# A change to a kernel

A Trainium2 kernel in Tile. Each change is traced through the code before it is run; then its result is given, and at the end why.

## The inputs

From the reference program:

~~~python
D_MODEL = 2048
BATCH = 1
SEQ = 1024
DEPTH = 1
D_MIX = D_MODEL
D_GMLP = D_MIX // 2
D_LRU = D_MIX - D_GMLP
CHUNK = 128
GMLP_HEAD_DIM = 128
N_GMLP_HEADS = D_GMLP // GMLP_HEAD_DIM
LRU_BLOCK = 128
N_LRU_BLOCKS = D_LRU // LRU_BLOCK
CONV_WIDTH = 4
LRU_C = 8.0
D_PLE = 256
EPS = 1e-6
D_IN_PROJ = 3 * D_GMLP + 2 * D_LRU
kernel_name = "hymba_gmlp_rglru_sandwich_ple"
_first_inputs = setup_inputs
_narrow_inputs = setup_inputs
~~~

The reference program's inputs, by name, type and shape:

~~~text
x: float32 [1, 1024, 2048]
p: float32 [1, 1, 1024, 256]
pre_g: float32 [1, 2048]
w_in: float32 [1, 2048, 5120]
gmlp_ln_g: float32 [1, 1024]
gmlp_ln_b: float32 [1, 1024]
gmlp_ws: float32 [1, 8, 128, 128]
gmlp_bs: float32 [1, 8, 128]
conv_w: float32 [1, 4, 1, 1024]
conv_b: float32 [1, 1024]
w_a: float32 [1, 8, 128, 128]
b_a: float32 [1, 8, 128]
w_x: float32 [1, 8, 128, 128]
b_x: float32 [1, 8, 128]
lam: float32 [1, 1024]
gmlp_out_g: float32 [1, 1024]
lru_out_g: float32 [1, 1024]
w_out: float32 [1, 2048, 2048]
post_g: float32 [1, 2048]
w_pe: float32 [1, 256, 2048]
w_pg: float32 [1, 2048, 2048]
~~~

## The kernel

This version passes the check below. Lines that stand in the diff are not repeated here, as marked.

~~~python
from contextlib import ExitStack
import concourse.bass as bass
import concourse.tile as tile
from concourse import mybir
from concourse.masks import make_identity
from concourse._compat import with_exitstack
F32 = mybir.dt.float32
F32R = mybir.dt.float32r
AF = mybir.ActivationFunctionType
ALU = mybir.AluOpType
P = 128
T = 1024
D = 2048
NK = D // P
# ... lines 15 to 20 stand in the diff
_n = 0
for _name, _w in _COLS:
    _OFF[_name] = _n
    _n += _w
NCOL = _n
@with_exitstack
def block_kernel(ctx: ExitStack, tc: tile.TileContext, xT, pT, w_z, w_v, w_o, w_g, w_e,
                 wsT, w_ax, cols, bs, outT):
    nc = tc.nc
# ... lines 30 to 139 stand in the diff
        nc.vector.reciprocal(out=z, in_=z)
        nc.vector.tensor_tensor(out=z, in0=z, in1=y, op=ALU.mult)
        nc.vector.tensor_tensor(out=z2, in0=z, in1=z, op=ALU.mult)
        nc.vector.memset(q, 1.0 / 19.0)
        for d in (17, 15, 13, 11, 9, 7, 5, 3, 1):
            nc.vector.tensor_tensor(out=q, in0=q, in1=z2, op=ALU.mult)
            nc.vector.tensor_scalar(out=q, in0=q, scalar1=1.0 / d, scalar2=None, op0=ALU.add)
        nc.vector.tensor_tensor(out=q, in0=q, in1=z, op=ALU.mult)
        nc.vector.tensor_scalar(out=z2, in0=lam, scalar1=-1.0, scalar2=0.0, op0=ALU.mult, op1=ALU.max)
# ... lines 149 to 244 stand in the diff
            for h in range(4 * n, 4 * n + 4):
# ... lines 246 to 389 stand in the diff
    from concourse.bass_utils import run_bass_kernel_spmd
    f = {k: np.asarray(v) for k, v in inputs.items()}
    def blocks(w):
        k, n = w.shape
        return w.reshape(k // P, P, n // P, P).transpose(2, 1, 0, 3).reshape(n // P, P, k)
    w_in = f["w_in"][0]
    wz = np.concatenate([w_in[:, :1024], w_in[:, 2048:]], axis=1)
    w_out = np.concatenate([f["w_out"][0][1024:], f["w_out"][0][:1024]], axis=0)
    cols = {
        "pre_g": f["pre_g"][0].reshape(16, P).T,
        "ln_g": f["gmlp_ln_g"][0].reshape(8, P).T,
        "ln_b": f["gmlp_ln_b"][0].reshape(8, P).T,
        "conv_w": f["conv_w"][0].reshape(4, 8, P).transpose(2, 1, 0).reshape(P, 32),
        "conv_b": f["conv_b"][0].reshape(8, P).T,
        "b_a": f["b_a"][0].T,
        "b_x": f["b_x"][0].T,
        "lam": f["lam"][0].reshape(8, P).T,
        "gmlp_out_g": f["gmlp_out_g"][0].reshape(8, P).T,
        "lru_out_g": f["lru_out_g"][0].reshape(8, P).T,
        "post_g": f["post_g"][0].reshape(16, P).T,
    }
    arrays = {
        "xT": f["x"][0].T.reshape(NK, P, T),
        "pT": f["p"][0, 0].T.reshape(2, P, T),
        "w_z": blocks(wz),
        "w_v": w_in[:, 1024:2048].reshape(NK, P, 2, 512).transpose(2, 0, 1, 3),
        "w_o": blocks(w_out),
# ... lines 417 to 428 stand in the diff
    with tile.TileContext(nc) as tc:
        block_kernel(tc, *args)
    r = run_bass_kernel_spmd(nc, [arrays], core_ids=[0])
    out = r.results[0]["outT"]
    return np.ascontiguousarray(out.reshape(D, T).T).reshape(1, T, D)
~~~

## The check

Each version is built for the chip and then run in the instruction-level simulator with its race detector on. The run must end, and the outputs must be finite and agree with the reference within bounds. A version can fail by a data race, a semaphore race, a deadlock, NaN or inf, wrong values, a read of memory that it has not written, or a refusal by the build. The simulator fills memory that was never written with NaN and refuses most reads of bytes that still belong to an earlier tile. Tile gives a tile its slot at its first write; tiles of one tag take their slots in the order in which the code first writes them, while other ready work may be reordered; a deadlock over slots is found when the kernel is built. The race detector takes semaphore waits and drains, with what follows from them, as order. Queue order serves between TensorE's matmuls and transposes, except in the row-tile case below; on another engine it does not order a compute instruction's write after an earlier compute instruction's read, whatever the distance. It also counts as data races, when nothing orders them, two engines on one PSUM bank and 32-partition quadrant, reads included; two matmuls from different row tiles of one tiling mode into one bank and quadrant; and two Pool instructions in which different Q7 cores both read or both write the same 16 partitions, the cores being counted from each operand's start partition. A wait on an engine's compute instruction covers its earlier compute instructions. Most reads of SBUF or PSUM bytes last written under another tensor's name are refused, padding included.

## Change 1, to the kernel above

~~~diff
--- before.py
+++ after.py
@@ -15,6 +15,8 @@
 NH = 8
 TH = 512
 EPS = 1e-6
+N_T4 = 14
+N_PE = 3
 _COLS = [("pre_g", 16), ("ln_g", 8), ("ln_b", 8), ("conv_w", 32), ("conv_b", 8), ("b_a", 8),
          ("b_x", 8), ("lam", 8), ("gmlp_out_g", 8), ("lru_out_g", 8), ("post_g", 16)]
 _OFF = {}
@@ -30,110 +32,128 @@
     cpool = ctx.enter_context(tc.tile_pool(name="const", bufs=1))
     apool = ctx.enter_context(tc.tile_pool(name="act", bufs=NK))
     wpool = ctx.enter_context(tc.tile_pool(name="wts", bufs=1))
+    tpool = ctx.enter_context(tc.tile_pool(name="t4", bufs=N_T4))
     zp = ctx.enter_context(tc.tile_pool(name="zp", bufs=3, space=bass.MemoryType.PSUM))
     gp = ctx.enter_context(tc.tile_pool(name="gp", bufs=2, space=bass.MemoryType.PSUM))
     dpool = ctx.enter_context(tc.tile_pool(name="spill", bufs=1, space=bass.MemoryType.DRAM))
-    y_d = [dpool.tile([P, T], F32, name=f"y_d{i}") for i in range(NK)]
-    m_d = [dpool.tile([P, T], F32, name=f"m_d{i}") for i in range(NH)]
+    y_d = [dpool.tile([P, T], F32, name=f"y_d{i}") for i in range(NH)]
     o_d = [dpool.tile([P, T], F32, name=f"o_d{i}") for i in range(NK)]
     cv = cpool.tile([P, NCOL], F32, name="cv")
     ones = cpool.tile([P, P], F32, name="ones")
+    ones_r = cpool.tile([P, P], F32R, name="ones_r")
     ident = cpool.tile([P, P], F32, name="ident")
     def col(name, i):
         o = _OFF[name] + i
         return cv[:, o:o + 1]
-    def load_w(src):
-        raw = wpool.tile([P, 512], F32, tag="raw", bufs=3, name="w_raw")
+    def t4(name, dtype=F32, shape=(P, T)):
+        return tpool.tile(list(shape), dtype, tag="t4", name=name)
+    HALF = [slice(0, TH), slice(TH, T)]
+    def split(hi, lo, src, scale=None):
+        if scale is None:
+            nc.scalar.activation(out=hi, in_=src, func=AF.Copy)
+            nc.vector.tensor_tensor(out=lo, in0=src, in1=hi.bitcast(F32), op=ALU.subtract)
+        else:
+            nc.scalar.activation(out=hi, in_=src, func=AF.Copy, scale=scale)
+            nc.vector.scalar_tensor_tensor(out=lo, in0=src, scalar=scale, in1=hi.bitcast(F32),
+                                           op0=ALU.mult, op1=ALU.subtract)
+    def load_w(src, n=512):
+        raw = wpool.tile([P, n], F32, tag="raw", bufs=3, name="w_raw")
         nc.sync.dma_start(out=raw, in_=src)
-        hl = wpool.tile([P, 2, 512], F32R, tag="hl", bufs=6, name="w_hl")
-        nc.scalar.activation(out=hl[:, 0], in_=raw, func=AF.Copy)
-        nc.vector.tensor_tensor(out=hl[:, 1], in0=raw, in1=hl[:, 0].bitcast(F32), op=ALU.subtract)
+        hl = wpool.tile([P, 2, n], F32R, tag="hl", bufs=6, name="w_hl")
+        split(hl[:, 0], hl[:, 1], raw)
         return hl
-    def split_act(src, scale, name):
-        a = apool.tile([P, 2, T], F32R, tag="act", name=name)
-        if scale is None:
-            nc.scalar.activation(out=a[:, 0], in_=src, func=AF.Copy)
-            nc.vector.tensor_tensor(out=a[:, 1], in0=src, in1=a[:, 0].bitcast(F32), op=ALU.subtract)
-        else:
-            nc.scalar.activation(out=a[:, 0], in_=src, func=AF.Copy, scale=scale)
-            nc.vector.scalar_tensor_tensor(out=a[:, 1], in0=src, scalar=scale,
-                                           in1=a[:, 0].bitcast(F32), op0=ALU.mult, op1=ALU.subtract)
-        return a
-    def mm6(ps, hl, j, a, first, last):
+    def act_tile(name):
+        return apool.tile([P, 2, T], F32R, tag="act", name=name)
+    def mms(ps, hl, j, a, first, last, halves=(0, 1)):
         wh, wl = hl[:, 0, j * P:(j + 1) * P], hl[:, 1, j * P:(j + 1) * P]
-        for h in range(2):
-            s = slice(h * TH, (h + 1) * TH)
-            nc.tensor.matmul(ps[:, s], lhsT=wh, rhs=a[:, 0, s], start=first, stop=False)
-        for h in range(2):
-            s = slice(h * TH, (h + 1) * TH)
-            nc.tensor.matmul(ps[:, s], lhsT=wh, rhs=a[:, 1, s], start=False, stop=False)
-        for h in range(2):
-            s = slice(h * TH, (h + 1) * TH)
-            nc.tensor.matmul(ps[:, s], lhsT=wl, rhs=a[:, 0, s], start=False, stop=last)
-    def block(w, b, acts, n=NK):
+        for n, (w, x) in enumerate(((wh, a[0]), (wh, a[1]), (wl, a[0]))):
+            for h in halves:
+                nc.tensor.matmul(ps[:, HALF[h]], lhsT=w, rhs=x[:, HALF[h]],
+                                 start=first and n == 0, stop=last and n == 2)
+    def hl_of(a):
+        return (a[:, 0], a[:, 1])
+    def block(w, b, acts, n=NK, by_half=None):
         ps = zp.tile([P, T], F32, tag="z", name="z")
-        for c in range(0, n, 4):
-            m = min(4, n - c)
-            hl = load_w(w[b][:, c * P:(c + m) * P]) if m == 4 else load_w2(w[b])
-            for j in range(m):
-                mm6(ps, hl, j, acts[c + j], c + j == 0, c + j == n - 1)
+        hls = []
+        for h in ((0, 1),) if by_half is None else ((0,), (1,)):
+            for k in range(n):
+                c = k // 4
+                if len(hls) == c:
+                    m = min(4, n - 4 * c) * P
+                    hls.append(load_w(w[b][:, 4 * c * P:4 * c * P + m], m))
+                mms(ps, hls[c], k % 4, hl_of(acts[k]), k == 0, k == n - 1, h)
+            if by_half is not None:
+                by_half(ps, h[0])
         return ps
-    def load_w2(src):
-        raw = wpool.tile([P, 256], F32, tag="raw", bufs=3, name="w_raw")
-        nc.sync.dma_start(out=raw, in_=src)
-        hl = wpool.tile([P, 2, 256], F32R, tag="hl", bufs=6, name="w_hl")
-        nc.scalar.activation(out=hl[:, 0], in_=raw, func=AF.Copy)
-        nc.vector.tensor_tensor(out=hl[:, 1], in0=raw, in1=hl[:, 0].bitcast(F32), op=ALU.subtract)
-        return hl
-    def group(wbs, get_act, hook=None):
+    def group(wbs, get_act, hook=None, staged=0):
         pss = [zp.tile([P, T], F32, tag="z", name="z") for _ in wbs]
-        acts = [get_act(0)]
+        acts = []
+        def need(k):
+            while len(acts) < min(NK, k + 1):
+                acts.append(get_act(len(acts)))
+        need(0)
         for c in range(0, NK, 4):
             hls = [load_w(w[b][:, c * P:(c + 4) * P]) for w, b in wbs]
-            for j in range(4):
-                while len(acts) < min(NK, c + j + 3):
-                    acts.append(get_act(len(acts)))
-                for ps, hl in zip(pss, hls):
-                    mm6(ps, hl, j, acts[c + j], c + j == 0, c + j == NK - 1)
-                if hook is not None:
-                    hook(c + j)
+            for halves in ((0,), (1,)) if c < staged else ((0, 1),):
+                for k in range(c, c + 4):
+                    need(k + 2)
+                    for ps, hl in zip(pss, hls):
+                        mms(ps, hl, k - c, hl_of(acts[k]), k == 0, k == NK - 1, halves)
+                    if hook is not None and halves[-1] == 1:
+                        hook(k)
         return pss, acts
-    def rsqrt_small(dst, src, pool, n):
-        s = pool.tile([P, n], F32, tag="rs_s", name="rs_s")
+    def rsqrt_small(dst, src, n):
+        s = cpool.tile([P, n], F32, tag=f"rs_s{n}", bufs=2, name="rs_s")
         nc.scalar.activation(out=s, in_=src, func=AF.Sqrt)
         nc.vector.reciprocal(out=dst, in_=s)
         nc.vector.tensor_tensor(out=s, in0=dst, in1=dst, op=ALU.mult)
         nc.vector.tensor_tensor(out=s, in0=s, in1=src, op=ALU.mult)
         nc.vector.tensor_scalar(out=s, in0=s, scalar1=-0.5, scalar2=1.5, op0=ALU.mult, op1=ALU.add)
         nc.vector.tensor_tensor(out=dst, in0=dst, in1=s, op=ALU.mult)
-    def rms_small(acc, n, dst):
+    def rms_small(accs, n, dst):
+        m = dst.shape[1]
         ps = gp.tile([P, TH], F32, tag="g", name="g")
-        for j in range(8):
-            nc.tensor.matmul(ps[:, j:j + 1], lhsT=acc[:, j * P:(j + 1) * P], rhs=ones[:, 0:1],
-                             start=True, stop=True)
-        v = cpool.tile([P, 8], F32, tag="rms_v", name="rms_v")
-        nc.vector.tensor_scalar(out=v, in0=ps[:, 0:8], scalar1=1.0 / n, scalar2=EPS,
+        for j in range(m):
+            for i, acc in enumerate(accs):
+                nc.tensor.matmul(ps[:, j:j + 1], lhsT=acc[:, j * P:(j + 1) * P], rhs=ones[:, 0:1],
+                                 start=i == 0, stop=i == len(accs) - 1)
+        v = cpool.tile([P, m], F32, tag=f"rms_v{m}", bufs=2, name="rms_v")
+        nc.vector.tensor_scalar(out=v, in0=ps[:, 0:m], scalar1=1.0 / n, scalar2=EPS,
                                 op0=ALU.mult, op1=ALU.add)
-        rsqrt_small(dst, v, cpool, 8)
-    def spread(src, dst, pool, tag="diag", bufs=1):
-        dg = pool.tile([P, 8, P], F32, tag=tag, bufs=bufs, name="diag")
-        nc.vector.tensor_tensor(out=dg, in0=ident.unsqueeze(1).broadcast_to([P, 8, P]),
-                                in1=src.unsqueeze(2).broadcast_to([P, 8, P]), op=ALU.mult)
+        rsqrt_small(dst, v, m)
+    def spread(src):
+        hi = cpool.tile([P, 4], F32R, tag="sp_hi", bufs=2, name="sp_hi")
+        lo = cpool.tile([P, 4], F32R, tag="sp_lo", bufs=2, name="sp_lo")
+        split(hi, lo, src)
+        dg = t4("diag", F32R, (P, 2, 4, P))
+        ps = gp.tile([P, TH], F32, tag="g", name="g")
+        for i, r in enumerate((hi, lo)):
+            nc.vector.tensor_tensor(out=dg[:, i], in0=ident.unsqueeze(1).broadcast_to([P, 4, P]),
+                                    in1=r.bitcast(F32).unsqueeze(2).broadcast_to([P, 4, P]), op=ALU.mult)
+            nc.tensor.matmul(ps, lhsT=ones_r, rhs=dg[:, i].rearrange("p a b -> p (a b)"),
+                             start=i == 0, stop=i == 1)
+        return ps
+    def spread_sb(src, name):
+        dst = t4(name)
         for h in range(2):
-            ps = gp.tile([P, TH], F32, tag="g", name="g")
-            nc.tensor.matmul(ps, lhsT=ones, rhs=dg[:, 4 * h:4 * h + 4, :], start=True, stop=True)
-            nc.scalar.activation(out=dst[:, h * TH:(h + 1) * TH], in_=ps, func=AF.Copy)
+            nc.scalar.activation(out=dst[:, HALF[h]], in_=spread(src[:, 4 * h:4 * h + 4]), func=AF.Copy)
+        return dst
+    def add_sq(acc, src, tmp, first):
+        if first:
+            nc.scalar.activation(out=acc, in_=src, func=AF.Square)
+        else:
+            nc.scalar.activation(out=tmp, in_=src, func=AF.Square)
+            nc.gpsimd.tensor_tensor(out=acc, in0=acc, in1=tmp, op=ALU.add)
     nc.scalar.dma_start(out=cv, in_=cols)
     nc.vector.memset(ones, 1.0)
+    nc.vector.tensor_copy(out=ones_r, in_=ones)
     make_identity(nc, ident)
-    lam = cv[:, _OFF["lam"]:_OFF["lam"] + 8]
+    small = {n: cpool.tile([P, 8], F32, name=f"r_{n}") for n in ("x", "a", "b", "o")}
     cs = cpool.tile([P, 8], F32, name="cs")
     ncs = cpool.tile([P, 8], F32, name="ncs")
-    with tc.tile_pool(name="lamp", bufs=1) as lp:
-        y = lp.tile([P, 8], F32, name="lam_y")
-        z = lp.tile([P, 8], F32, name="lam_z")
-        z2 = lp.tile([P, 8], F32, name="lam_z2")
-        q = lp.tile([P, 8], F32, name="lam_q")
+    def softplus8():
+        lam = cv[:, _OFF["lam"]:_OFF["lam"] + 8]
+        y, z, z2, q = (cpool.tile([P, 8], F32, name=f"lam_{n}") for n in ("y", "z", "z2", "q"))
         nc.scalar.activation(out=y, in_=lam, func=AF.Abs)
         nc.scalar.activation(out=y, in_=y, func=AF.Exp, scale=-1.0)
         nc.vector.tensor_scalar(out=z, in0=y, scalar1=2.0, scalar2=None, op0=ALU.add)
@@ -149,96 +169,87 @@
         nc.vector.scalar_tensor_tensor(out=q, in0=q, scalar=2.0, in1=z2, op0=ALU.mult, op1=ALU.add)
         nc.vector.tensor_scalar(out=cs, in0=q, scalar1=8.0, scalar2=None, op0=ALU.mult)
         nc.vector.tensor_scalar(out=ncs, in0=q, scalar1=-8.0, scalar2=None, op0=ALU.mult)
-    small = {n: cpool.tile([P, 8], F32, name=f"r_{n}") for n in ("x", "a", "b", "o")}
-    rb = cpool.tile([P, T], F32, name="rb")
-    with tc.tile_pool(name="xs", bufs=1) as xs:
-        acc = xs.tile([P, T], F32, name="accx")
-        def get_x(k):
-            xr = xs.tile([P, T], F32, tag="xr", bufs=3, name="xr")
-            nc.sync.dma_start(out=xr, in_=xT[k])
-            a = split_act(xr, col("pre_g", k), "xa")
-            if k == 0:
-                nc.scalar.activation(out=acc, in_=xr, func=AF.Square)
-            else:
-                sq = xs.tile([P, T], F32, tag="sq", bufs=2, name="sq")
-                nc.scalar.activation(out=sq, in_=xr, func=AF.Square)
-                nc.gpsimd.tensor_tensor(out=acc, in0=acc, in1=sq, op=ALU.add)
-            return a
-        def x_norm(k):
-            if k == NK - 2:
-                rms_small(acc, D, small["x"])
-                spread(small["x"], rb, xs, tag="sq", bufs=2)
-        (z_xb0, z_gb0, z_xb1), xa = group([(w_z, 16), (w_z, 24), (w_z, 17)], get_x, x_norm)
-    with tc.tile_pool(name="lru", bufs=1) as lp:
-        acc = lp.tile([P, T], F32, name="accb")
-        wg_all = {}
-        def evac_xb(b, z):
-            xb = lp.tile([P, T + 3], F32, tag="xb", name="xb")
-            nc.vector.memset(xb[:, 0:3], 0.0)
-            nc.vector.tensor_tensor(out=xb[:, 3:], in0=z, in1=rb, op=ALU.mult)
-            xc = lp.tile([P, T], F32, tag="xc", name="xc")
-            cw = [col("conv_w", 4 * b + j) for j in range(4)]
-            nc.vector.tensor_scalar(out=xc, in0=xb[:, 3:], scalar1=cw[3], scalar2=col("conv_b", b),
-                                    op0=ALU.mult, op1=ALU.add)
-            for j in (2, 1, 0):
-                nc.vector.scalar_tensor_tensor(out=xc, in0=xb[:, j:j + T], scalar=cw[j], in1=xc,
-                                               op0=ALU.mult, op1=ALU.add)
-            return xc
-        def evac_gb(z):
-            g = lp.tile([P, T], F32, tag="gb", name="gb")
-            nc.vector.tensor_tensor(out=g, in0=z, in1=rb, op=ALU.mult)
-            return g
-        def lru(b, xc, g):
-            wg = lp.tile([P, 2, P], F32, tag="wg", bufs=2, name="wg")
-            nc.sync.dma_start(out=wg, in_=w_ax[b])
-            r = lp.tile([P, T], F32, tag="r", name="r")
-            i = lp.tile([P, T], F32, tag="i", name="i")
-            for n, (dst, bias) in enumerate(((r, "b_a"), (i, "b_x"))):
-                for h in range(2):
-                    s = slice(h * TH, (h + 1) * TH)
-                    ps = gp.tile([P, TH], F32, tag="g", name="g")
-                    nc.tensor.matmul(ps, lhsT=wg[:, n], rhs=xc[:, s], start=True, stop=True)
-                    nc.scalar.activation(out=dst[:, s], in_=ps, func=AF.Sigmoid, bias=col(bias, b))
-            th = lp.tile([P, T], F32, tag="th", name="th")
-            nc.scalar.activation(out=th, in_=r, func=AF.Tanh, scale=cs[:, b:b + 1])
-            nc.vector.tensor_tensor(out=i, in0=i, in1=xc, op=ALU.mult)
-            q = lp.tile([P, T], F32, tag="q", name="q")
-            nc.scalar.activation(out=q, in_=g, func=AF.Sigmoid)
-            nc.vector.tensor_tensor(out=g, in0=g, in1=q, op=ALU.mult)
-            nc.scalar.activation(out=r, in_=r, func=AF.Exp, scale=ncs[:, b:b + 1])
-            nc.scalar.activation(out=q, in_=r, func=AF.Square)
-            nc.vector.scalar_tensor_tensor(out=th, in0=q, scalar=1.0, in1=th, op0=ALU.add, op1=ALU.mult)
-            nc.scalar.activation(out=th, in_=th, func=AF.Sqrt)
-            nc.vector.memset(th[:, 0:1], 1.0)
-            nc.vector.tensor_tensor(out=i, in0=i, in1=th, op=ALU.mult)
-            nc.vector.tensor_tensor_scan(out=q, data0=r, data1=i, initial=0.0, op0=ALU.mult, op1=ALU.add)
-            nc.vector.tensor_tensor(out=q, in0=q, in1=g, op=ALU.mult)
-            nc.gpsimd.dma_start(out=y_d[b], in_=q)
-            if b == 0:
-                nc.scalar.activation(out=acc, in_=q, func=AF.Square)
-            else:
-                nc.scalar.activation(out=th, in_=q, func=AF.Square)
-                nc.gpsimd.tensor_tensor(out=acc, in0=acc, in1=th, op=ALU.add)
-        xc = evac_xb(0, z_xb0)
-        g = evac_gb(z_gb0)
-        z_xb = z_xb1
-        for b in range(NH):
-            if b > 0:
-                if b > 1:
-                    z_xb = block(w_z, 16 + b, xa)
-                z_gb = block(w_z, 24 + b, xa)
-                xc = evac_xb(b, z_xb)
-                g = evac_gb(z_gb)
-            lru(b, xc, g)
-        rms_small(acc, D // 2, small["b"])
-    with tc.tile_pool(name="vp", bufs=1) as vp:
-        ws = vp.tile([P, NH, P], F32, name="ws")
-        nc.sync.dma_start(out=ws, in_=wsT)
-        for h in range(NH):
-            nc.gpsimd.affine_select(out=ws[:, h], in_=ws[:, h], compare_op=ALU.is_ge, fill=0.0,
-                                    base=0, pattern=[[1, P]], channel_multiplier=-1)
-        mb = vp.tile([P, NH, P], F32, name="mb")
-        nc.sync.dma_start(out=mb, in_=bs.broadcast_to([P, NH * P]).rearrange("p (h t) -> p h t", h=NH))
+    accx = t4("accx")
+    rbs = []
+    def get_x(k):
+        xr = t4("xr")
+        nc.sync.dma_start(out=xr, in_=xT[k])
+        a = act_tile("xa")
+        split(a[:, 0], a[:, 1], xr, col("pre_g", k))
+        add_sq(accx, xr, xr, k == 0)
+        return a
+    def x_norm(k):
+        if k == 2:
+            softplus8()
+        if k == NK - 3:
+            rms_small([accx], D, small["x"])
+            rbs.append(spread_sb(small["x"], "rb"))
+    (z_xb0, z_gb0, z_xb1), xa = group([(w_z, 16), (w_z, 24), (w_z, 17)], get_x, x_norm)
+    rb = rbs[0]
+    accb = t4("accb")
+    def scaled(z, name):
+        t = t4(name)
+        nc.vector.tensor_tensor(out=t, in0=z, in1=rb, op=ALU.mult)
+        return t
+    def conv(b, xb):
+        xc = t4("xc")
+        cw = [col("conv_w", 4 * b + j) for j in range(4)]
+        nc.vector.tensor_scalar(out=xc, in0=xb, scalar1=cw[3], scalar2=col("conv_b", b),
+                                op0=ALU.mult, op1=ALU.add)
+        for j in (2, 1, 0):
+            n = 3 - j
+            nc.vector.scalar_tensor_tensor(out=xc[:, n:], in0=xb[:, :T - n], scalar=cw[j],
+                                           in1=xc[:, n:], op0=ALU.mult, op1=ALU.add)
+        return xc
+    def lru(b, xb, g):
+        wg = wpool.tile([P, 2 * P], F32, tag="raw", bufs=3, name="wg")
+        nc.sync.dma_start(out=wg, in_=w_ax[b])
+        wgs = cpool.tile([P, 2, 2 * P], F32R, tag="wgs", bufs=1, name="wgs")
+        split(wgs[:, 0], wgs[:, 1], wg)
+        xc = conv(b, xb)
+        xch, xcl = t4("xch", F32R), t4("xcl", F32R)
+        split(xch, xcl, xc)
+        r, i = t4("r"), t4("i")
+        for n, (dst, bias) in enumerate(((r, "b_a"), (i, "b_x"))):
+            wh, wl = wgs[:, 0, n * P:(n + 1) * P], wgs[:, 1, n * P:(n + 1) * P]
+            pss = [gp.tile([P, TH], F32, tag="g", name="g") for _ in HALF]
+            for m, (w, x) in enumerate(((wh, xch), (wh, xcl), (wl, xch))):
+                for ps, s in zip(pss, HALF):
+                    nc.tensor.matmul(ps, lhsT=w, rhs=x[:, s], start=m == 0, stop=m == 2)
+            for ps, s in zip(pss, HALF):
+                nc.scalar.activation(out=dst[:, s], in_=ps, func=AF.Sigmoid, bias=col(bias, b))
+        th = t4("th")
+        nc.scalar.activation(out=th, in_=r, func=AF.Tanh, scale=cs[:, b:b + 1])
+        nc.vector.tensor_tensor(out=i, in0=i, in1=xc, op=ALU.mult)
+        q = t4("q")
+        nc.scalar.activation(out=q, in_=g, func=AF.Sigmoid)
+        nc.vector.tensor_tensor(out=g, in0=g, in1=q, op=ALU.mult)
+        nc.scalar.activation(out=r, in_=r, func=AF.Exp, scale=ncs[:, b:b + 1])
+        nc.scalar.activation(out=q, in_=r, func=AF.Square)
+        nc.vector.scalar_tensor_tensor(out=th, in0=q, scalar=1.0, in1=th, op0=ALU.add, op1=ALU.mult)
+        nc.scalar.activation(out=th, in_=th, func=AF.Sqrt)
+        nc.vector.memset(th[:, 0:1], 1.0)
+        nc.vector.tensor_tensor(out=i, in0=i, in1=th, op=ALU.mult)
+        nc.vector.tensor_tensor_scan(out=q, data0=r, data1=i, initial=0.0, op0=ALU.mult, op1=ALU.add)
+        nc.vector.tensor_tensor(out=q, in0=q, in1=g, op=ALU.mult)
+        store.dma_start(out=y_d[b], in_=q)
+        add_sq(accb, q, th, b == 0)
+    store = nc.scalar
+    xb, g, xb1 = scaled(z_xb0, "xb"), scaled(z_gb0, "gb"), scaled(z_xb1, "xb")
+    lru(0, xb, g)
+    for b in range(1, NH):
+        xb = xb1 if b == 1 else scaled(block(w_z, 16 + b, xa), "xb")
+        g = scaled(block(w_z, 24 + b, xa), "gb")
+        lru(b, xb, g)
+    ws = t4("ws", shape=(P, NH, P))
+    nc.sync.dma_start(out=ws, in_=wsT)
+    for h in range(NH):
+        nc.gpsimd.affine_select(out=ws[:, h], in_=ws[:, h], compare_op=ALU.is_ge, fill=0.0,
+                                base=0, pattern=[[1, P]], channel_multiplier=-1)
+    mb = t4("mb", shape=(P, NH, P))
+    nc.sync.dma_start(out=mb, in_=bs.broadcast_to([P, NH * P]).rearrange("p (h t) -> p h t", h=NH))
+    ms = []
+    def mix_bias():
         for n in range(2):
             ps = gp.tile([P, TH], F32, tag="g", name="g")
             nc.tensor.matmul(ps, lhsT=ones, rhs=ws[:, 4 * n:4 * n + 4, :], start=True, stop=True)
@@ -246,144 +257,170 @@
                 o = (h - 4 * n) * P
                 nc.vector.scalar_tensor_tensor(out=mb[:, h], in0=ps[:, o:o + P], scalar=col("ln_b", h),
                                                in1=mb[:, h], op0=ALU.mult, op1=ALU.add)
-        for tq in range(2):
-            gv = vp.tile([P, 4, T], F32, tag="gv", bufs=1, name="gv")
-            st = vp.tile([P, 4, 2, 6], F32, tag="st", bufs=2, name="st")
-            for fh in range(2):
-                zz = [zp.tile([P, T], F32, tag="z", name="z") for _ in range(2)]
-                for k in range(NK):
-                    hl = load_w(w_v[fh, k])
-                    for j in range(4):
-                        t0 = (4 * tq + j) * P
-                        ps = zz[j // 2][:, (j % 2) * TH:(j % 2 + 1) * TH]
-                        xh, xl = xa[k][:, 0, t0:t0 + P], xa[k][:, 1, t0:t0 + P]
-                        nc.tensor.matmul(ps, lhsT=xh, rhs=hl[:, 0], start=k == 0, stop=False)
-                        nc.tensor.matmul(ps, lhsT=xh, rhs=hl[:, 1], start=False, stop=False)
-                        nc.tensor.matmul(ps, lhsT=xl, rhs=hl[:, 0], start=False, stop=k == NK - 1)
+    for tq in range(2):
+        gv = [t4("gv") for _ in range(4)]
+        st = cpool.tile([P, 4, 2, 6], F32, tag="st", bufs=1, name="st")
+        for fh in range(2):
+            zz = [zp.tile([P, T], F32, tag="z", name="z") for _ in range(2)]
+            for k in range(NK):
+                hl = load_w(w_v[fh, k])
                 for j in range(4):
-                    ps = zz[j // 2][:, (j % 2) * TH:(j % 2 + 1) * TH]
-                    dst = gv[:, j, fh * TH:(fh + 1) * TH]
-                    nc.scalar.activation(out=dst, in_=ps, func=AF.Gelu_apprx_tanh,
-                                         scale=small["x"][:, 4 * tq + j:4 * tq + j + 1])
-                    nc.vector.bn_stats(out=st[:, j, fh], in_=dst)
-            mv = vp.tile([P, 4, 2], F32, tag="mv", bufs=2, name="mv")
+                    t0 = (4 * tq + j) * P
+                    ps = zz[j // 2][:, HALF[j % 2]]
+                    xh, xl = xa[k][:, 0, t0:t0 + P], xa[k][:, 1, t0:t0 + P]
+                    nc.tensor.matmul(ps, lhsT=xh, rhs=hl[:, 0], start=k == 0, stop=False)
+                    nc.tensor.matmul(ps, lhsT=xh, rhs=hl[:, 1], start=False, stop=False)
+                    nc.tensor.matmul(ps, lhsT=xl, rhs=hl[:, 0], start=False, stop=k == NK - 1)
             for j in range(4):
-                nc.vector.bn_aggr(out=mv[:, j], in_=st[:, j].rearrange("p a b -> p (a b)"))
-            var = vp.tile([P, 4], F32, tag="var", bufs=2, name="var")
-            rv = vp.tile([P, 4], F32, tag="rv", bufs=2, name="rv")
-            nc.vector.tensor_scalar(out=var, in0=mv[:, :, 1], scalar1=EPS, scalar2=None, op0=ALU.add)
-            rsqrt_small(rv, var, vp, 4)
-            for j in range(4):
-                nc.vector.tensor_scalar(out=gv[:, j], in0=gv[:, j], scalar1=mv[:, j, 0:1],
-                                        scalar2=rv[:, j:j + 1], op0=ALU.subtract, op1=ALU.mult)
+                dst = gv[j][:, HALF[fh]]
+                nc.scalar.activation(out=dst, in_=zz[j // 2][:, HALF[j % 2]], func=AF.Gelu_apprx_tanh,
+                                     scale=small["x"][:, 4 * tq + j:4 * tq + j + 1])
+                nc.vector.bn_stats(out=st[:, j, fh], in_=dst)
+            if (tq, fh) == (0, 0):
+                rms_small([accb], D // 2, small["b"])
+                mix_bias()
+        mv = cpool.tile([P, 4, 2], F32, tag="mv", bufs=1, name="mv")
+        for j in range(4):
+            nc.vector.bn_aggr(out=mv[:, j], in_=st[:, j].rearrange("p a b -> p (a b)"))
+        var = cpool.tile([P, 4], F32, tag="var", bufs=1, name="var")
+        rv = cpool.tile([P, 4], F32, tag="rv", bufs=1, name="rv")
+        nc.vector.tensor_scalar(out=var, in0=mv[:, :, 1], scalar1=EPS, scalar2=None, op0=ALU.add)
+        rsqrt_small(rv, var, 4)
+        for j in range(4):
+            nc.vector.tensor_scalar(out=gv[j], in0=gv[j], scalar1=mv[:, j, 0:1],
+                                    scalar2=rv[:, j:j + 1], op0=ALU.subtract, op1=ALU.mult)
+        def mix(gv=gv, tq=tq):
             for h in range(NH):
+                if tq == 0:
+                    ms.append(t4("m"))
                 ps = gp.tile([P, TH], F32, tag="g", name="g")
                 for j in range(4):
-                    nc.tensor.matmul(ps[:, j * P:(j + 1) * P], lhsT=gv[:, j, h * P:(h + 1) * P],
+                    nc.tensor.matmul(ps[:, j * P:(j + 1) * P], lhsT=gv[j][:, h * P:(h + 1) * P],
                                      rhs=ws[:, h], start=True, stop=True)
-                m = vp.tile([P, 4, P], F32, tag="m", bufs=2, name="m")
                 nc.vector.scalar_tensor_tensor(
-                    out=m, in0=ps.rearrange("p (c t) -> p c t", c=4), scalar=col("ln_g", h),
+                    out=ms[h][:, HALF[tq]].rearrange("p (c t) -> p c t", c=4),
+                    in0=ps.rearrange("p (c t) -> p c t", c=4), scalar=col("ln_g", h),
                     in1=mb[:, h].unsqueeze(1).broadcast_to([P, 4, P]), op0=ALU.mult, op1=ALU.add)
-                nc.gpsimd.dma_start(out=m_d[h][:, tq * TH:(tq + 1) * TH],
-                                    in_=m.rearrange("p c t -> p (c t)"))
-    with tc.tile_pool(name="up", bufs=1) as up:
-        acc = up.tile([P, T], F32, tag="acc", name="acca")
-        for h in range(NH):
-            z_u = block(w_z, h, xa)
-            z_g = block(w_z, 8 + h, xa)
-            m = up.tile([P, T], F32, tag="ml", bufs=2, name="ml")
-            nc.sync.dma_start(out=m, in_=m_d[h])
-            u = up.tile([P, T], F32, tag="w2", bufs=4, name="u")
-            nc.vector.tensor_tensor(out=u, in0=z_u, in1=rb, op=ALU.mult)
-            nc.scalar.activation(out=u, in_=u, func=AF.Gelu_apprx_tanh)
-            nc.vector.tensor_tensor(out=m, in0=m, in1=u, op=ALU.mult)
-            g = up.tile([P, T], F32, tag="w2", bufs=4, name="ga")
-            nc.vector.tensor_tensor(out=g, in0=z_g, in1=rb, op=ALU.mult)
-            nc.scalar.activation(out=u, in_=g, func=AF.Sigmoid)
-            nc.vector.tensor_tensor(out=g, in0=g, in1=u, op=ALU.mult)
-            ya = up.tile([P, T], F32, tag="w2", bufs=4, name="ya")
-            nc.vector.tensor_tensor(out=ya, in0=m, in1=g, op=ALU.mult)
-            nc.gpsimd.dma_start(out=y_d[NH + h], in_=ya)
-            if h == 0:
-                nc.scalar.activation(out=acc, in_=ya, func=AF.Square)
-            else:
-                nc.scalar.activation(out=u, in_=ya, func=AF.Square)
-                nc.gpsimd.tensor_tensor(out=acc, in0=acc, in1=u, op=ALU.add)
-        sb = {n: up.tile([P, T], F32, name=f"s_{n}") for n in ("b", "a")}
-        spread(small["b"], sb["b"], up, tag="w2", bufs=4)
-        def get_y(k):
-            if k == NH:
-                rms_small(acc, D // 2, small["a"])
-                spread(small["a"], sb["a"], up, tag="w2", bufs=4)
-            yr = up.tile([P, T], F32, tag="ml", bufs=2, name="yr")
+        if tq == 0:
+            mix()
+    acca = None
+    for h in range(NH):
+        z_u = block(w_z, h, xa)
+        if h == 0:
+            mix()
+        u = scaled(z_u, "u")
+        nc.scalar.activation(out=u, in_=u, func=AF.Gelu_apprx_tanh)
+        nc.vector.tensor_tensor(out=ms[h], in0=ms[h], in1=u, op=ALU.mult)
+        g = scaled(block(w_z, 8 + h, xa), "ga")
+        nc.scalar.activation(out=u, in_=g, func=AF.Sigmoid)
+        nc.vector.tensor_tensor(out=g, in0=g, in1=u, op=ALU.mult)
+        nc.vector.tensor_tensor(out=ms[h], in0=ms[h], in1=g, op=ALU.mult)
+        if h == 0:
+            acca = t4("acca")
+        add_sq(acca, ms[h], u, h == 0)
+    s = [spread_sb(small["b"], "s_b"), None]
+    def get_y(k):
+        if k == NH:
+            rms_small([acca], D // 2, small["a"])
+            s[1] = spread_sb(small["a"], "s_a")
+        if k < NH:
+            yr = t4("yr")
             nc.sync.dma_start(out=yr, in_=y_d[k])
-            nc.vector.tensor_tensor(out=yr, in0=yr, in1=sb["b" if k < NH else "a"], op=ALU.mult)
-            g = col("lru_out_g", k) if k < NH else col("gmlp_out_g", k - NH)
-            return split_act(yr, g, "ya_hl")
-        acco = up.tile([P, T], F32, tag="acc", name="acco")
-        def evac_o(b, z):
-            o = up.tile([P, T], F32, tag="w2", bufs=4, name="o")
-            nc.vector.tensor_copy(out=o, in_=z)
-            nc.gpsimd.dma_start(out=o_d[b], in_=o)
-            if b == 0:
-                nc.scalar.activation(out=acco, in_=o, func=AF.Square)
-            else:
-                q = up.tile([P, T], F32, tag="w2", bufs=4, name="oq")
-                nc.scalar.activation(out=q, in_=o, func=AF.Square)
-                nc.gpsimd.tensor_tensor(out=acco, in0=acco, in1=q, op=ALU.add)
-        zs, ya = group([(w_o, 0), (w_o, 1), (w_o, 2)], get_y)
-        for b, z in enumerate(zs):
-            evac_o(b, z)
-        for b in range(3, NK):
-            evac_o(b, block(w_o, b, ya))
-    with tc.tile_pool(name="fin", bufs=1) as fp:
-        NPE = 3
-        pa = []
+        else:
+            yr = ms[k - NH]
+        nc.vector.tensor_tensor(out=yr, in0=yr, in1=s[k // NH], op=ALU.mult)
+        a = act_tile("ya")
+        split(a[:, 0], a[:, 1], yr, col("lru_out_g", k) if k < NH else col("gmlp_out_g", k - NH))
+        return a
+    acco = []
+    def evac_o(b, z):
+        o = t4("o")
+        nc.vector.tensor_copy(out=o, in_=z)
+        store.dma_start(out=o_d[b], in_=o)
+        if b == 0:
+            acco.append(t4("acco"))
+            add_sq(acco[0], o, None, True)
+        else:
+            add_sq(acco[0], o, t4("oq"), False)
+    zs, ya = group([(w_o, 0), (w_o, 1), (w_o, 2)], get_y)
+    for b, z in enumerate(zs):
+        evac_o(b, z)
+    for b in range(3, NK - 1):
+        evac_o(b, block(w_o, b, ya))
+    pa = []
+    for k in range(2):
+        pr = t4("pr")
+        nc.sync.dma_start(out=pr, in_=pT[k])
+        a = (t4("pah", F32R), t4("pal", F32R))
+        split(a[0], a[1], pr)
+        pa.append(a)
+    so = []
+    o_last = t4("o")
+    def last_half(ps, h):
+        q = t4("oq", shape=(P, TH))
+        nc.scalar.activation(out=q, in_=ps[:, HALF[h]], func=AF.Square)
+        nc.vector.tensor_copy(out=o_last[:, HALF[h]], in_=ps[:, HALF[h]])
+        dst = small["o"][:, 4 * h:4 * h + 4]
+        rms_small([acco[0][:, HALF[h]], q], D, dst)
+        so.append(spread(dst))
+    def block_e(b):
+        ps = zp.tile([P, T], F32, tag="z", name="z")
+        hl = load_w(w_e[b], 2 * P)
         for k in range(2):
-            pr = fp.tile([P, T], F32, tag="hr", bufs=2, name="pr")
-            nc.sync.dma_start(out=pr, in_=pT[k])
-            a = fp.tile([P, 2, T], F32R, tag="pa", bufs=2, name="pa")
-            nc.scalar.activation(out=a[:, 0], in_=pr, func=AF.Copy)
-            nc.vector.tensor_tensor(out=a[:, 1], in0=pr, in1=a[:, 0].bitcast(F32), op=ALU.subtract)
-            pa.append(a)
-        pe = []
-        so = rb
-        for b in range(NPE):
-            z = block(w_e, b, pa, n=2)
-            e = fp.tile([P, T], F32, tag="pe", bufs=NPE, name="pe")
-            nc.scalar.activation(out=e, in_=z, func=AF.Copy)
-            pe.append(e)
-            if b == 1:
-                rms_small(acco, D, small["o"])
-            if b == 2:
-                spread(small["o"], so, fp, tag="hr", bufs=2)
-        def get_h(k):
-            xr = fp.tile([P, T], F32, tag="hr", bufs=2, name="xr2")
-            nc.sync.dma_start(out=xr, in_=xT[k])
-            o = fp.tile([P, T], F32, tag="or", bufs=2, name="or_")
+            mms(ps, hl, k, pa[k], k == 0, k == 1)
+        return ps
+    block(w_o, NK - 1, ya, by_half=last_half)
+    pe = []
+    for b in range(N_PE):
+        z = block_e(b)
+        e = t4("pe")
+        nc.scalar.activation(out=e, in_=z, func=AF.Copy)
+        pe.append(e)
+    def get_h(k):
+        xr = t4("xr2")
+        nc.sync.dma_start(out=xr, in_=xT[k])
+        if k < NK - 1:
+            o = t4("or")
             nc.sync.dma_start(out=o, in_=o_d[k])
-            nc.vector.scalar_tensor_tensor(out=o, in0=o, scalar=col("post_g", k), in1=so,
-                                           op0=ALU.mult, op1=ALU.mult)
-            nc.gpsimd.tensor_tensor(out=xr, in0=xr, in1=o, op=ALU.add)
-            return split_act(xr, None, "ha")
-        ha = None
-        def finish(b, z, e):
-            s = fp.tile([P, T], F32, tag="hr", bufs=2, name="sg")
-            nc.scalar.activation(out=s, in_=z, func=AF.Sigmoid)
-            nc.vector.tensor_tensor(out=s, in0=s, in1=e, op=ALU.mult)
-            nc.vector.tensor_tensor(out=s, in0=s, in1=ha[b][:, 0].bitcast(F32), op=ALU.add)
-            nc.gpsimd.tensor_tensor(out=s, in0=s, in1=ha[b][:, 1].bitcast(F32), op=ALU.add)
-            nc.gpsimd.dma_start(out=outT[b], in_=s)
-        zs, ha = group([(w_g, 0), (w_g, 1), (w_g, 2)], get_h)
-        for b, z in enumerate(zs):
-            finish(b, z, pe[b])
-        for b in range(3, NK):
-            if b < NPE:
-                finish(b, block(w_g, b, ha), pe[b])
-            else:
-                e = block(w_e, b, pa, n=2)
-                finish(b, block(w_g, b, ha), e)
+        else:
+            o = o_last
+        a = act_tile("ha")
+        for h in range(2):
+            nc.vector.scalar_tensor_tensor(out=o[:, HALF[h]], in0=o[:, HALF[h]], scalar=col("post_g", k),
+                                           in1=so[h], op0=ALU.mult, op1=ALU.mult)
+        for c in HALF if k < 4 else (slice(0, T),):
+            eng = nc.vector if k < 2 else nc.gpsimd
+            eng.tensor_tensor(out=xr[:, c], in0=xr[:, c], in1=o[:, c], op=ALU.add)
+            split(a[:, 0, c], a[:, 1, c], xr[:, c])
+        return a
+    ha = []
+    def finish(b, z, e, cuts=(slice(0, T),)):
+        hs = t4("hs")
+        nc.gpsimd.tensor_tensor(out=hs, in0=ha[b][:, 0].bitcast(F32), in1=ha[b][:, 1].bitcast(F32), op=ALU.add)
+        sg = t4("sg")
+        for c in cuts:
+            nc.scalar.activation(out=sg[:, c], in_=z[:, c], func=AF.Sigmoid)
+            nc.vector.tensor_tensor(out=sg[:, c], in0=sg[:, c], in1=e[:, c], op=ALU.mult)
+            nc.vector.tensor_tensor(out=sg[:, c], in0=sg[:, c], in1=hs[:, c], op=ALU.add)
+            store.dma_start(out=outT[b][:, c], in_=sg[:, c])
+    zs, ha = group([(w_g, 0), (w_g, 1), (w_g, 2)], get_h, staged=4)
+    for b, z in enumerate(zs):
+        finish(b, z, pe[b])
+    for b in range(3, NK):
+        e = pe[b] if b < N_PE else block_e(b)
+        if b < NK - 1:
+            finish(b, block(w_g, b, ha), e)
+            continue
+        hs = t4("hs")
+        nc.gpsimd.tensor_tensor(out=hs, in0=ha[b][:, 0].bitcast(F32), in1=ha[b][:, 1].bitcast(F32), op=ALU.add)
+        sg = t4("sg")
+        def last_out(z, h, e=e, b=b, hs=hs, sg=sg):
+            c = HALF[h]
+            nc.scalar.activation(out=sg[:, c], in_=z[:, c], func=AF.Sigmoid)
+            nc.vector.tensor_tensor(out=sg[:, c], in0=sg[:, c], in1=e[:, c], op=ALU.mult)
+            nc.vector.tensor_tensor(out=sg[:, c], in0=sg[:, c], in1=hs[:, c], op=ALU.add)
+            nc.sync.dma_start(out=outT[b][:, c], in_=sg[:, c])
+        block(w_g, b, ha, by_half=last_out)
 def kernel(**inputs):
     import numpy as np
     import concourse.bacc as bacc
@@ -417,12 +454,12 @@
         "w_g": blocks(f["w_pg"][0]),
         "w_e": blocks(f["w_pe"][0]),
         "wsT": f["gmlp_ws"][0].transpose(2, 0, 1),
-        "w_ax": np.stack([f["w_a"][0], f["w_x"][0]], axis=2),
+        "w_ax": np.concatenate([f["w_a"][0], f["w_x"][0]], axis=2),
         "cols": np.concatenate([cols[n] for n, _ in _COLS], axis=1),
         "bs": f["gmlp_bs"][0].reshape(1, NH * P),
     }
     arrays = {k: np.ascontiguousarray(v) for k, v in arrays.items()}
-    nc = bacc.Bacc("TRN2", target_bir_lowering=False, num_devices=1)
+    nc = bacc.Bacc("TRN2", target_bir_lowering=False, num_devices=1, dynamic_dma_scratch_size=1024)
     args = [nc.dram_tensor(k, v.shape, mybir.dt.from_np(v.dtype), kind="ExternalInput").ap()
             for k, v in arrays.items()]
     args.append(nc.dram_tensor("outT", (NK, P, T), F32, kind="ExternalOutput").ap())
~~~

### Trace

1. Hunks in order.
   - Constants: `N_T4 = 14`, `N_PE = 3`.
   - Pools and helpers: pool `t4` with one tag `t4` and 14 slots. `m_d` goes and `y_d` shrinks to 8. `ones_r` is new. `split`, `load_w`, `mms`, `block(by_half)`, `group(staged)`, `rms_small(accs)`, `spread` and `add_sq` are new or rewritten.
   - Softplus becomes `softplus8()`, called at k == 2.
   - Phase pools vanish: x, LRU, v, u, output and final phases draw the large tiles of those pools from `t4`. Gates use F32R pairs and tag `wgs`.
   - Mixing: `ws`, `mb`, `gv` and eight resident `ms` tiles move to `t4`; `mix()` is called at two places.
   - Output: `last_half` keeps two `gp` tiles in `so`. `get_h`, `finish` and `last_out` work in halves.
   - Host: `w_ax` is concatenated; `dynamic_dma_scratch_size=1024`.

2. Space. `act` is 16 × 8192 = 131072. `wts` is 3 × 2048 + 6 × 4096 = 30720. `t4` is 14 × 4096 = 57344.
   For `const`: `cv`, `ones`, `ones_r` and `ident` are 4 × 512 = 2048. Six two-buffer small tags, padded to 32 B, take 384. `wgs` takes 2048, `small` 128, `cs`/`ncs` 64, the four lam tiles 128, `st` 192, and `mv`/`var`/`rv` 96. That is 5088.
   The sum is 224224. The Trainium skill's SBUF page gives 224 KiB = 229376 per partition before the DMA scratch. If the scratch argument counts bytes per partition, about 228,000 remain, so about 4,000 are free. No printed DMA is issued from gpsimd any more. PSUM is 3 × 2 + 2 = 8 banks. The sums fit on that reading.

3. x phase. `hook(13)` fires after `need(15)`, so all sixteen `get_x` calls are traced and `accx` is complete before `rms_small([accx], D, small["x"])`. In `rms_small`, column j starts with `start=i == 0`. That clears the bank's bits but not the data, and finished columns are not accumulated again. In `spread`, column (a b) of `dg` has one nonzero per partition row, so the matmul gives src[b, a], which is time 128a + b, matching `acc[:, j * P:(j + 1) * P]`. Live `t4` tiles are `accx`, some `xr`, `diag` and `rb`. Nothing sticks here.

4. LRU. `conv` uses n = 3 − j: j = 2 shifts by 1, j = 0 by 3, and the first n columns receive no term, equal to the old zero padding. `w_ax[b]` is now [128, 256] with w_a first, matching `wgs[:, 0, n * P:...]`. The peak for b = 0 is at most `rb`, `g`, `xb1`, `xc`, `xch`, `xcl`, `r`, `i`, `th`, `q` and `accb`, with `xb` at most a twelfth. Twelve fit in 14. The two `gp` tiles per gate free after their Sigmoids. No blockage.

5. Mixing, first trip (tq = 0). Before the loop, live `t4` tiles are `rb` (read later by `scaled`), `accb`, `ws`, `mb`: four. The four `gv` are first written by the Gelu at fh = 0, making eight. After fh = 0, `rms_small([accb], ...)` is the last read of `accb`, leaving seven.
   Then `if tq == 0: mix()` writes `ms[0]`..`ms[7]`. At h = 6, seven tiles plus `ms[0..6]` make 14, exactly full. Does `ms[7]` block? Its matmuls, the last readers of this trip's `gv`, write only PSUM, and `ps` needs a `gp` slot that `ms[5]`'s instruction frees. So the four `gv` release before `ms[7]` is written. That trip closes with `rb`, `ws`, `mb` and eight `ms`: 11 slots.

6. Second trip (tq = 1): can four new `gv` be placed? `gv = [t4("gv") for _ in range(4)]` needs four slots, and the first writes are at fh = 0, `dst = gv[j][:, HALF[fh]]`, j = 0..3. Which of the 11 could free first?
   - `rb` is read by `u = scaled(z_u, "u")`, whose own `t4` tile is first written after all `gv`.
   - `ws` is read by `rhs=ws[:, h]` in the second `mix()`.
   - `mb` is read by `in1=mb[:, h]` in the same place.
   - `ms[0..7]` have only their first half written; the second comes from `HALF[tq]` in that `mix()`, and later the `ms[h]` multiplies read them.
   The first three `gv` take slots 12, 13 and 14. `gv[3]` is a fifteenth live tile.

7. Does any earlier release help `gv[3]`? `gv[0..2]` are read by `lhsT=gv[j][:, h * P:(h + 1) * P]` in the second `mix()`. For each h that group of matmuls also reads `gv[3]`. They also follow the normalisation, which uses `rv` from `rsqrt_small(rv, var, 4)`, built from all four `mv`, including j = 3. So no `gv` finishes its last read for all h before `gv[3]` is written. `ws`, `mb` and `ms` finish only through those matmuls or later ones. `rb` finishes only after the `u` and `ga` tiles, which queue behind `gv[3]` in tag order. Freeing `gv[3]`'s slot therefore depends on `gv[3]` itself being written: a closed cycle over slots.

8. Check of the count. Could two of these share a slot or leave the tag? `def t4` passes `tag="t4"` for every name and `shape=(P, NH, P)` is the same 4096 bytes. The pool has `bufs=N_T4`, 14, with no override. A half-written `ms[h]` keeps its whole slot. `accb` is already excluded, and `diag` from the x phase is long gone. The minimum is 1 + 1 + 1 + 8 + 4 = 15 against 14. Reordering of ready work cannot help, because first writes within the tag keep code order. The finding stands.

9. Remaining places. `block(w_o, NK - 1, ya, by_half=last_half)` keeps four `hl` of six and works on separate banks per half. `so` holds both `gp` slots, and no later `gp` tile is requested. `get_h` reads one PSUM input, `so[h]`, beside an SBUF `o`. GpSimd operands `xr`, `o`, `hs` and the `ha` halves are in SBUF. `o_last` is written in both halves before `get_h(15)`. No earlier fault appears there.

10. Weighing. The slot cycle at tq = 1 does not depend on data or timing, and would be met while the kernel is built, before any simulated value. The space sum leaves a small residual risk of a build refusal, depending on how the scratch size is counted. No race or wrong value was found. The forecast is a deadlock over `t4` slots, with `gv[3]` of the second trip waiting for the fifteenth slot of fourteen.

Verdict before the run: it deadlocks (chance of passing: 3 in 100).

### Result

The version deadlocked.

~~~text
DeadlockException: Deadlock detected!
Tile gv_3320 (needed by I-3602, InstActivation from kernel.py::276) is waiting for a slot of tag 't4' of pool 't4' (bufs=14); all of that tag's slots are held by gv_3317, gv_3318, gv_3319, m_3261, m_3268, m_3275, m_3282, m_3289, m_3296, m_3303, m_3310, mb_2641, rb_595, ws_2631.
Tile z_4074 (needed by I-4080, InstMatmult from kernel.py::71) is waiting for a slot of tag 'z' (without tag= or offset=, a tile's tag is its name) of pool 'zp' (bufs=3); all of that tag's slots are held by z_3323, z_3605, z_3905.
Tile w_hl_4259 (needed by I-4260, InstActivation from kernel.py::53) is waiting for a slot of tag 'hl' of pool 'wts' (bufs=6); all of that tag's slots are held by w_hl_4077, w_hl_4106, w_hl_4135, w_hl_4164, w_hl_4201, w_hl_4230.
Tile w_raw_4349 (needed by I-4350, InstDMACopy from kernel.py::61) is waiting for a slot of tag 'raw' of pool 'wts' (bufs=3); all of that tag's slots are held by w_raw_4257, w_raw_4286, w_raw_4320.
If the tiles on a line above must be live at the same time, raise bufs= for their tag or give some of them another tag.
  line 466, in kernel: with tile.TileContext(nc) as tc:
~~~

## Trying a fix

Steps 5 to 8 found it: `gv_3320` waits at `bufs=14`, held by three `gv`, eight `m`, `mb_2641`, `rb_595` and `ws_2631`. The repair must supply a fifteenth slot; giving up one of six `hl` slots, also 4096 bytes, pays for it.

~~~diff
--- before.py
+++ after.py
@@ -16,5 +16,5 @@
 TH = 512
 EPS = 1e-6
-N_T4 = 14
+N_T4 = 15
 N_PE = 3
 _COLS = [("pre_g", 16), ("ln_g", 8), ("ln_b", 8), ("conv_w", 32), ("conv_b", 8), ("b_a", 8),
@@ -60,5 +60,5 @@
         raw = wpool.tile([P, n], F32, tag="raw", bufs=3, name="w_raw")
         nc.sync.dma_start(out=raw, in_=src)
-        hl = wpool.tile([P, 2, n], F32R, tag="hl", bufs=6, name="w_hl")
+        hl = wpool.tile([P, 2, n], F32R, tag="hl", bufs=5, name="w_hl")
         split(hl[:, 0], hl[:, 1], raw)
         return hl
~~~

Fifteen slots hold the whole second-trip set, after which the second `mix()` frees four. The total stays at 224224 bytes. Five `hl` slots cover the most held at once: four in a `by_half` block, three in `group`, whose later loads wait only on matmuls already supplied. The `z`, `hl` and `raw` lines should go with the first. Remaining risk lies in a hidden race, not reached by the failed build. Chance of passing: 84 in 100.

The patched version passed the check.

The run confirms that fifteen `t4` slots with five `hl` slots build, run and agree with the reference in the simulator; the patched version was not run on a chip. The patch cures the fault. The second `mix()` frees six slots, not four, since `ws` and `mb` have their last reads there too. It gives up one of six `hl` buffers, so weight pairs can be prepared less far ahead.

## Why change 1 failed

The deciding rule comes from the check's text: a tile takes its slot at its first write, and the first writes of one tag keep code order, so a tag needs as many slots as tiles that must be live together. In the old kernel `gv` and `m` had their own tags in pool `vp`, and each `m` was spilled to `m_d`, so no half-written result held a slot into the second trip.

On a chip. The build stops while the instructions are being ordered, so no program exists and nothing reaches a chip.

The trace in hindsight. The forecast was right, and steps 5 to 8 decided it.

Step 1 says that `finish` works in halves, which is false: its default `cuts=(slice(0, T),)` takes the whole width, and no printed call passes `cuts`. This has no effect on the forecast. One wording in step 3 is false too, without effect on the forecast: a column (a b) of `dg` has a single nonzero, at partition b, not one per partition row; the product src[b, a] given there is right. Recounted, `const` at 5088, the total of 224224, the sum 1 + 1 + 1 + 8 + 4 = 15 and the full 14 at `ms[6]` all stand.

Step 2 rested on a guess about how the scratch size is counted. The patched version keeps the same total and passed, so that total fits, but its run does not show whether all of the about 4,000 bytes counted as free are there. Step 9 named no second fault, and the run of the patched version showed none.

To carry over. When tiles from separate pools are merged under one shared tag, list what is live at each group of first writes, on every loop trip, and count partly written tiles kept for a later trip as full slots.
